# A change to a kernel

A Trainium2 kernel in Tile. Each change is traced through the code before it is run; then its result is given, and at the end why.

## The inputs

From the reference program:

~~~python
D_MODEL = 1024
BATCH = 1
SEQ = 1024
DEPTH = 1
DEC_BATCH = 8
DEC_SEQ = 8
PAST_LEN = 8192
PAGE_SIZE = 128
D_MIX = D_MODEL
D_A = D_MIX // 2
A_HEADS = 8
A_HEAD_DIM = D_A // A_HEADS
CHUNK = 128
D_B = D_MIX // 4
CONV_B = 31
D_C = D_MIX - D_A - D_B
CONV_C = 3
D_IN = 2 * D_A + 2 * D_B + 3 * D_C
D_FF = 4 * D_MODEL
EPS = 1e-6
kernel_name = "hybrid_chunkmlp_conformerconv_shortconv_step"
_first_inputs = setup_inputs
_narrow_inputs = setup_inputs
~~~

The reference program's inputs, by name, type and shape:

~~~text
x_prompt: float32 [1, 1024, 1024]
x_sample: float32 [8, 8, 1024]
state_conv_b: float32 [1, 8, 30, 256]
state_conv_c: float32 [1, 8, 2, 256]
norm1_g: float32 [1, 1024]
w_in: float32 [1, 1024, 2304]
a_ln_g: float32 [1, 512]
a_ln_b: float32 [1, 512]
a_ws: float32 [1, 8, 128, 128]
a_bias: float32 [1, 8, 128]
b_conv_w: float32 [1, 31, 256]
b_conv_b: float32 [1, 256]
b_ln_g: float32 [1, 256]
b_ln_b: float32 [1, 256]
c_conv_w: float32 [1, 3, 256]
w_out: float32 [1, 1024, 1024]
norm2_g: float32 [1, 1024]
w_ff1: float32 [1, 1024, 4096]
w_ff2: float32 [1, 4096, 1024]
norm_f_g: float32 [1024]
~~~

## The kernel

This version passes the check below. Parts that the changes do not touch are left out, as marked.

~~~python
from collections import deque
from contextlib import ExitStack
import concourse.bass as bass
import concourse.tile as tile
from concourse import mybir
from concourse._compat import with_exitstack
F32 = mybir.dt.float32
F32R = mybir.dt.float32r
AF = mybir.ActivationFunctionType
ALU = mybir.AluOpType
AX = mybir.AxisListType
P = 128
NT = 1088
NPR = 1024
CH = [(0, 384), (384, 384), (768, 320)]
KT = 8
CM = 384
EPS = 1e-6
RATE = 2.4
SEQ = list(range(26))
H = 272
G2 = 2 * H
PAD = 4
NCB = 30
NCC = 2
NSEQ = 8
TS = 8
GW = NCB + NPR + NSEQ * (NCB + TS)
XW = NCC + NPR + NSEQ * (NCC + TS)
C_G1, C_G2, C_GF, C_CB, C_LG, C_LB, C_WB, C_WC, C_AB = 0, 8, 16, 24, 26, 28, 30, 92, 98
NPAR = 102
@with_exitstack
def tile_trunk_step(ctx: ExitStack, tc: tile.TileContext, x, w, par, wst, wss, abias, lng, lnb, stb, stc,
                    y, nbp, ncp, nbs, ncs, nvs):
    nc = tc.nc
    pool = ctx.enter_context(tc.tile_pool(name="main", bufs=1))
    ring = ctx.enter_context(tc.tile_pool(name="ring", bufs=2))
    scr = ctx.enter_context(tc.tile_pool(name="scr", bufs=3))
    first = ctx.enter_context(ExitStack())
    psum = first.enter_context(tc.tile_pool(name="psum", bufs=8, space=bass.MemoryType.PSUM))
    dram = ctx.enter_context(tc.tile_pool(name="dram", bufs=1, space=bass.MemoryType.DRAM))
    ctx.enter_context(tc.manual_schedule())
    act, dve, gp, pe, sp = nc.scalar, nc.vector, nc.gpsimd, nc.tensor, nc.sync
    cnt = [0]
    def nm(s):
        cnt[0] += 1
        return f"{s}_{cnt[0]}"
    pairs = []
    def pair(i):
        return pairs[0].tile([P, 1024], F32, tag=f"pp{i % 4}", name=nm("pp"))
    turn = [0]
    at_bank = []
    def new_pair():
        turn[0] += 1
        return pair(turn[0])
    def bank():
        if pairs:
            return (pair(at_bank.pop(0)) if at_bank else new_pair())[:, :512]
        return psum.tile([P, 512], F32, tag="mm", name=nm("mm"))
    def scratch(dt=F32, n=CM):
        return scr.tile([P, CM], dt, tag="scr", name=nm("scr"))[:, :n]
    def f(ap):
        return ap.bitcast(F32)
    xr_dram = x.rearrange("(k p) t -> p k t", p=P)
    y_dram = y.rearrange("(k p) t -> p k t", p=P)
    parT = pool.tile([P, NPAR], F32, tag="par", name="parT")
    sp.dma_start(out=parT, in_=par)
    pexp = pool.tile([P, 13], F32, tag="pexp", name="pexp")
    means = pool.tile([P, 2], F32R, tag="means", name="means")
    mean1k = means[:, 0:1].to_broadcast([P, P])
    mean1k_f, mean256_f = (f(means[:, i:i + 1]).to_broadcast([P, P]) for i in range(2))
    rcmp = pool.tile([P, 34], F32, tag="rcmp", name="rcmp")
    rcol = pool.tile([P, 9], F32, tag="rcol", name="rcol")
    def pc(c, i):
        return parT[:, c + i:c + i + 1]
    def halves(a, hi, lo, lo_eng):
        act.activation(out=hi, in_=a, func=AF.Copy)
        lo_eng.tensor_tensor(out=lo, in0=a, in1=f(hi), op=ALU.subtract)
        return hi, lo
    def mean_rows(col, parts):
        n = parts[0].shape[1]
        st = bank()[:, :n]
        for i, a in enumerate(parts):
            pe.matmul(st, col, a, start=i == 0, stop=i == len(parts) - 1)
        return st
    def rstd_half(col, parts, tok, temp=scratch, how=None):
        n = tok[1]
        st = mean_rows(col, parts)
        sc = temp(F32, n)
        dve.transpose(out=sc, in_=st)
        return (how or rstd_pow)(tok, sc)
    def rstd_newton(tok, sc):
        t0, n = tok
        v = sc.rearrange("p (b j) -> p j b", j=32)
        m, r = v[:, 1], v[:, 2]
        y0 = rcmp[:, t0 // 32:(t0 + n) // 32]
        dve.tensor_scalar(out=m, in0=v[:, 0], scalar1=EPS, scalar2=None, op0=ALU.add)
        act.activation(out=r, in_=m, func=AF.Sqrt)
        dve.reciprocal(out=y0, in_=r)
        dve.tensor_tensor(out=r, in0=y0, in1=y0, op=ALU.mult)
        dve.scalar_tensor_tensor(out=r, in0=r, scalar=-0.5, in1=m, op0=ALU.mult, op1=ALU.mult)
        dve.scalar_tensor_tensor(out=y0, in0=r, scalar=1.5, in1=y0, op0=ALU.add, op1=ALU.mult)
    def rstd_pow(tok, sc):
        t0, n = tok
        b0, nb = t0 // 32, n // 32
        rc = rcmp[:, b0:b0 + nb]
        gp.tensor_scalar(out=rc, in0=sc[:, :n].rearrange("p (b j) -> p b j", j=32)[:, :, 0],
                         scalar1=EPS, scalar2=None, op0=ALU.add)
        gp.tensor_tensor(out=rc, in0=rc, in1=pexp[:, :nb], op=ALU.pow)
    def rstd_bcast(tok, out):
        t0, n = tok
        b0, nb = t0 // 32, n // 32
        dve.transpose(out=out.rearrange("p (b j) -> p b j", j=32),
                      in_=rcmp[:, b0:b0 + nb].unsqueeze(2).to_broadcast([P, nb, 32]))
    raws = {}
    wts = {}
    def load(i, tag="raw"):
        raws[i] = ring.tile([P, 1024], F32, tag=tag, name=nm("raw"))
        sp.dma_start(out=raws[i], in_=w[SEQ[i]])
    def split(i, lo_eng, hi_t=None, lo_t=None):
        raw = raws.pop(i)
        hi = ring.tile([P, 1024], F32R, tag="hi", name=nm("whi")) if hi_t is None else hi_t
        lo = ring.tile([P, 1024], F32R, tag="lo", name=nm("wlo")) if lo_t is None else lo_t
        act.activation(out=hi, in_=raw, func=AF.Copy)
        lo_eng.tensor_tensor(out=lo, in0=raw, in1=f(hi), op=ALU.subtract)
        wts[i] = (hi, lo)
    def mm3(ps, a, b, first, last, chain=False):
        (ah, al), (bh, bl) = a, b
        pe.matmul(ps, ah, bh, start=first, stop=False, skip_group_check=chain)
        pe.matmul(ps, ah, bl, start=False, stop=False, skip_group_check=chain)
        pe.matmul(ps, al, bh, start=False, stop=last, skip_group_check=chain)
    def hl(t, s):
        return t[0][:, s], t[1][:, s]
    xh = [pool.tile([P, NT], F32R, tag=f"ah{k}", name=f"xh{k}") for k in range(KT)]
    xl = [pool.tile([P, NT], F32R, tag=f"al{k}", name=f"xl{k}") for k in range(KT)]
    mix = pool.tile([P, 4, NT], F32, tag="cm", name="mix")
    rb = pool.tile([P, NT], F32, tag="rb", name="rb")
    XR = KT * CM
    bufA = pool.tile([P, 4352], F32, tag="cn", name="bufA")
    bufB = pool.tile([P, 4352], F32, tag="yh", name="bufB")
    bufV = pool.tile([P, 4352], F32R, tag="yl", name="bufV")
    wsS = pool.tile([P, 1088], F32R, tag="v", name="wsS")
# ... lines 143 to 156 left out
    wvh = [pool.tile([P, 1024], F32R, tag=f"yth{i}", name=f"wvh{i}") for i in range(4)]
    wvl = [pool.tile([P, 1024], F32R, tag=f"ytl{i}", name=f"wvl{i}") for i in range(4)]
    def x_load(c, k0, k1):
        t0, n = CH[c]
        sp.dma_start(out=xraw[c][:, k0:k1, :n], in_=xr_dram[:, k0:k1, t0:t0 + n])
    def x_split(c, k):
        t0, n = CH[c]
        src = xraw[c][:, k, :n]
        act.activation(out=xh[k][:, t0:t0 + n], in_=src, func=AF.Copy, scale=pc(C_G1, k))
        dve.scalar_tensor_tensor(out=xl[k][:, t0:t0 + n], in0=src, scalar=pc(C_G1, k),
                                 in1=f(xh[k][:, t0:t0 + n]), op0=ALU.mult, op1=ALU.subtract)
    def x_sq(c, k):
        n = CH[c][1]
        act.activation(out=xraw[c][:, k:k + 2, :n], in_=xraw[c][:, k:k + 2, :n], func=AF.Square)
    def x_sum(c):
        t0, n = CH[c]
        v = xraw[c]
        if c < 2:
            dve.tensor_reduce(out=rb[:, t0:t0 + n], in_=v[:, :, :n].rearrange("p k t -> p t k"), op=ALU.add, axis=AX.X)
            return
        return [lambda a=a, o=o: gp.tensor_tensor(out=o, in0=v[:, 0:a, :n] if a > 1 else v[:, 0, :n],
                                                  in1=v[:, a:2 * a, :n] if a > 1 else v[:, 1, :n], op=ALU.add)
                for a, o in ((4, v[:, 0:4, :n]), (2, v[:, 0:2, :n]), (1, rb[:, t0:t0 + n]))]
    def x_half(c):
        t0, n = CH[c]
        xpart[c] = halves(rb[:, t0:t0 + n], scratch(F32R, n), scratch(F32R, n), dve if c else gp)
    def x_stats(c):
        xpow[c] = rstd_half(mean1k, xpart.pop(c), CH[c], how=lambda tok, sc: lambda: rstd_pow(tok, sc))
    xpart = {}
    xpow = {}
    def x_rcol(c):
        t0 = CH[c][0]
        xpow.pop(c)()
        i0, b0 = 3 * c, t0 // 32
        for q in range(4):
            ps = slice(32 * q, 32 * q + 32)
            if c < 2:
                gp.tensor_copy(out=rcol[ps, i0:i0 + 3], in_=rcmp[ps, b0 + q:b0 + q + 9:4])
            else:
                gp.tensor_copy(out=rcol[ps, i0:i0 + 2], in_=rcmp[ps, b0 + q:b0 + q + 5:4])
                gp.tensor_copy(out=rcol[ps, i0 + 2:i0 + 3], in_=rcmp[ps, 30 + q:31 + q])
    VB = [0, 128, 256, 384, 512, 640, 768, 896, 960]
    vps = {}
    def v_mm(i, k):
        if i not in vps:
            vps[i] = bank()
        b = VB[i]
        s = slice(512 * (k % 2), 512 * (k % 2) + 512)
        mm3(vps[i], (xh[k][:, b:b + P], xl[k][:, b:b + P]), (wvh[k // 2][:, s], wvl[k // 2][:, s]),
            k == 0, k == KT - 1)
    def v_tile(i, mid=None, at=6):
        for k in range(KT):
            if k == at and mid:
                mid()
            v_mm(i, k)
    def v_gelu(i):
        r = i % 2
        vt, t = v32[r], bst[:, r]
        act.activation(out=vt, in_=vps.pop(i), func=AF.Gelu_apprx_tanh, scale=rcol[:, i:i + 1])
        dve.bn_stats(out=t[:, 0:6], in_=vt)
        dve.bn_aggr(out=t[:, 6:8], in_=t[:, 0:6])
        gp.tensor_scalar(out=t[:, 1:2], in0=t[:, 7:8], scalar1=EPS, scalar2=None, op0=ALU.add)
        gp.tensor_tensor(out=t[:, 1:2], in0=t[:, 1:2], in1=pexp[:, 0:1], op=ALU.pow)
        dve.scalar_tensor_tensor(out=vt, in0=vt, scalar=t[:, 6:7], in1=lngT, op0=ALU.subtract, op1=ALU.mult)
    def v_split(i):
        r = i % 2
        vt, t = v32[r], bst[:, r]
        act.activation(out=vh[r], in_=vt, func=AF.Copy, scale=t[:, 1:2])
        dve.scalar_tensor_tensor(out=vl[r], in0=vt, scalar=t[:, 1:2], in1=f(vh[r]), op0=ALU.mult, op1=ALU.subtract)
        if i == 8:
            dve.scalar_tensor_tensor(out=vt[64:128], in0=vt[64:128], scalar=t[64:128, 1:2], in1=lnbT[64:128],
                                     op0=ALU.mult, op1=ALU.add)
            sp.dma_start(out=nvs, in_=vt[64:128, :])
    def v_mix(i):
        r = i % 2
# ... lines 232 to 262 left out
    for kp in range(4):
        if kp == 0:
            raws[0] = ring.tile([P, 1024], F32, tag="raw", name="wv0")
            for k in range(2):
                sp.dma_start(out=raws[0][:, 512 * k:512 * k + 512], in_=w[0, :, 512 * k:512 * k + 512])
                x_load(0, k, k + 1)
        else:
# ... lines 270 to 273 left out
    wsr = ring.tile([P, 1024], F32, tag="raw", name="wsr")
    sp.dma_start(out=wsr, in_=wst)
    wsr2 = ring.tile([P, 1024], F32, tag="raw", name="wsr2")
    sp.dma_start(out=wsr2[64:128, :512], in_=wss)
    sp.dma_start(out=lngT, in_=lng.partition_broadcast(P))
    raw = raws.pop(0)
    for k in range(2):
        s = slice(512 * k, 512 * k + 512)
        dve.tensor_copy(out=wvh[0][:, s], in_=raw[:, s])
        (dve if k else gp).tensor_tensor(out=wvl[0][:, s], in0=raw[:, s], in1=f(wvh[0][:, s]), op=ALU.subtract)
# ... lines 284 to 318 left out
    for h in range(2):
        sp.dma_start(out=abT[64 * h:64 * h + 64], in_=abias[h].partition_broadcast(64))
    sp.dma_start(out=lnbT[64:128], in_=lnb.partition_broadcast(64))
    wv3 = wsr.rearrange("p (h t) -> p h t", h=8)
    gp.affine_select(out=wv3, in_=wv3, pattern=[[0, 8], [1, P]], channel_multiplier=-1, base=0,
                     compare_op=ALU.is_ge, fill=0.0)
    ws3 = wsr2[64:128, :512].rearrange("p (h t) -> p h t", h=8)
    gp.affine_select(out=ws3, in_=ws3, pattern=[[0, 8], [1, 64]], channel_multiplier=-1, base=0,
                     compare_op=ALU.is_ge, fill=0.0)
    act.activation(out=bufV[:, 2048:3072], in_=wsr, func=AF.Copy)
    gp.tensor_tensor(out=bufV[:, 3072:4096], in0=wsr, in1=f(bufV[:, 2048:3072]), op=ALU.subtract)
# ... lines 330 to 333 left out
    gp.tensor_tensor(out=wsS[64:128, 512:1024], in0=wsr2[64:128, :512], in1=f(wsS[64:128, 0:512]), op=ALU.subtract)
# ... lines 335 to 344 left out
        ps = bank()
# ... lines 346 to 381 left out
    for c in range(3):
        rstd_bcast(CH[c], rb[:, CH[c][0]:sum(CH[c])])
    bg = deque()
    credit = [0.0]
    def pop(n):
        credit[0] += n
        while credit[0] >= 1:
            credit[0] -= 1
            if bg:
                bg.popleft()()
            if bgs:
                bgs.popleft()()
    nxt = [4]
    lo_of = [gp]
    def ahead(j):
        if j + 1 < len(SEQ):
            split(j + 1, lo_of[0])
        if j + 3 < len(SEQ):
            load(j + 3)
    def job(body, now=True):
        j = nxt[0]
        nxt[0] += 1
        if now:
            ahead(j)
        body(wts.pop(j))
    def wsl(wt, k):
        return hl(wt, slice(P * k, P * k + P))
    def xs(c, k):
        t0, n = CH[c]
        return xh[k][:, t0:t0 + n], xl[k][:, t0:t0 + n]
    def in_job(evac, extra=None, npop=0):
        def body(wt):
            for c in range(3):
                t0, n = CH[c]
                ps = bank()
                for k in range(KT):
                    mm3(ps[:, :n], wsl(wt, k), xs(c, k), k == 0, k == KT - 1)
                if extra:
                    extra(c)
                evac(c, ps[:, :n], slice(t0, t0 + n), n)
                pop(npop)
        job(body)
    late = [lambda: (v_gelu(7), v_split(6), v_mix(5)), lambda: (v_gelu(8), v_split(7), v_mix(6)),
            lambda: (v_split(8), v_mix(7))]
    glu = gbuf = None
    accs = [None, None]
    stmp = []
    bgs = deque()
    def g_sl(ft, c):
        t0, n = CH[c]
        m = min(n, NPR - t0)
        out = [(slice(0, m), glu[:, ft, NCB + t0:NCB + t0 + m])]
        if t0 + n > NPR:
            out.append((slice(m, n), glu[:, ft, NCB + NPR:].rearrange("p (n t) -> p n t", n=NSEQ)[:, :, NCB:]))
        return out
    def x_sl(cx, ft, c):
        t0, n = CH[c]
        m = min(n, NPR - t0)
        out = [(slice(0, m), cx[:, ft, NCC + t0:NCC + t0 + m])]
        if t0 + n > NPR:
            out.append((slice(m, n), cx[:, ft, NCC + NPR:].rearrange("p (n t) -> p n t", n=NSEQ)[:, :, NCC:]))
        return out
    def shaped(ap, dst):
        return ap if len(dst.shape) == 2 else ap.rearrange("p (n t) -> p n t", n=NSEQ)
# ... lines 446 to 449 left out
        def tap(j):
            w, src, d = pc(C_WB, 31 * ft + j), glu[:, ft, j:j + NPR], dst[:, :NPR]
            if j:
                dve.scalar_tensor_tensor(out=d, in0=src, scalar=w, in1=d, op0=ALU.mult, op1=ALU.add)
            else:
                dve.tensor_scalar(out=d, in0=src, scalar1=w, scalar2=pc(C_CB, ft), op0=ALU.mult, op1=ALU.add)
        def tap_s(j):
            w, src = pc(C_WB, 31 * ft + j), smp[:, :, j:j + TS]
            if j:
                t = stmp[j % 4].rearrange("p (n t) -> p n t", n=NSEQ)
                act.activation(out=t, in_=src, func=AF.Copy, scale=w)
                gp.tensor_tensor(out=sd, in0=sd, in1=t, op=ALU.add)
            else:
                act.activation(out=sd, in_=src, func=AF.Identity, scale=w, bias=pc(C_CB, ft))
# ... lines 464 to 466 left out
    def make_glu():
        nonlocal glu, gbuf
        gbuf = pool.tile([P, 2 * GW + NT + 256], F32, tag="cn", name="gbuf")
        glu = gbuf[:, :2 * GW].rearrange("p (f t) -> p f t", f=2)
        accs[0] = gbuf[:, 2 * GW:2 * GW + NT]
        stmp.extend(gbuf[:, 2 * GW + NT + 64 * i:2 * GW + NT + 64 * i + 64] for i in range(4))
        stbd = stb.rearrange("(f p) n t -> p f n t", p=P)
        for ft in range(2):
            gp.memset(glu[:, ft, 0:NCB], 0.0)
            sp.dma_start(out=glu[:, ft, NCB + NPR:].rearrange("p (n t) -> p n t", n=NSEQ)[:, :, :NCB], in_=stbd[:, ft])
    def g_evac(ft):
        def ev(c, ps, s, n):
            sc = scratch()
            dve.tensor_tensor(out=sc[:, :n], in0=ps, in1=rb[:, s], op=ALU.mult)
            act.activation(out=sc[:, :n], in_=sc[:, :n], func=AF.Sigmoid)
            for m, d in g_sl(ft, c):
                gp.tensor_tensor(out=d, in0=shaped(sc[:, m], d), in1=shaped(rb[:, s][:, m], d), op=ALU.mult)
        return ev
    def a_evac(ft):
        def ev(c, ps, s, n):
            for m, d in g_sl(ft, c):
                dve.tensor_tensor(out=d, in0=shaped(ps[:, m], d), in1=d, op=ALU.mult)
        return ev
    ya = [None, None]
    yb = [None, None]
    yc = [None, None]
    def u_evac(ut):
        def ev(c, ps, s, n):
            sc = scratch()
            dve.tensor_tensor(out=sc[:, :n], in0=ps, in1=rb[:, s], op=ALU.mult)
            act.activation(out=sc[:, :n], in_=sc[:, :n], func=AF.Gelu_apprx_tanh)
            gp.tensor_tensor(out=sc[:, :n], in0=sc[:, :n], in1=mix[:, ut, s], op=ALU.mult)
            act.activation(out=ya[0][:, ut, s], in_=sc[:, :n], func=AF.Copy)
            gp.tensor_tensor(out=ya[1][:, ut, s], in0=sc[:, :n], in1=f(ya[0][:, ut, s]), op=ALU.subtract)
        return ev
    def g0_body(wt):
        done = []
        for c in range(3):
            t0, n = CH[c]
            ps = bank()
            for k in range(KT):
                mm3(ps[:, :n], wsl(wt, k), xs(c, k), k == 0, k == KT - 1)
            late[c]()
            done.append((c, ps[:, :n], slice(t0, t0 + n), n))
        make_glu()
        for a in done:
            g_evac(0)(*a)
    job(g0_body)
    in_job(a_evac(0), extra=lambda c: v_mix(8) if c == 0 else None)
    conv31(0)
    in_job(g_evac(1), npop=RATE)
    in_job(a_evac(1), npop=RATE)
    accs[1] = pool.tile([P, NT], F32, tag="v", name="acc1")
# ... lines 520 to 524 left out
    def tails(buf, hist, seq, smp):
        sp.dma_start(out=seq, in_=buf[:, :, NPR:NPR + hist])
        for ft in range(2):
            sp.dma_start(out=smp[:, ft],
                         in_=buf[:, ft, hist + NPR:].rearrange("p (n t) -> p n t", n=NSEQ)[:, :, TS:TS + hist])
    ya[0] = pool.tile([P, 4, NT], F32R, tag="yh", name="yah")
    ya[1] = pool.tile([P, 4, NT], F32R, tag="yl", name="yal")
# ... lines 532 to 535 left out
    CX = 2 * XW
    cbuf = pool.tile([P, CX + NT], F32, tag="cm", name="cbuf")
    cx = cbuf[:, :CX].rearrange("p (f t) -> p f t", f=2)
    c3 = [cbuf[:, CX:CX + NT], None]
    lnm, lnq = gbuf[:, 0:CM], gbuf[:, CM:2 * CM]
    stcd = stc.rearrange("(f p) n t -> p f n t", p=P)
    for ft in range(2):
        gp.memset(cx[:, ft, 0:NCC], 0.0)
        sp.dma_start(out=cx[:, ft, NCC + NPR:].rearrange("p (n t) -> p n t", n=NSEQ)[:, :, :NCC], in_=stcd[:, ft])
    yc[0] = [pool.tile([P, NT], F32R, tag=f"yth{2 + i}", name=f"ych{i}") for i in range(2)]
    yc[1] = [pool.tile([P, NT], F32R, tag=f"ytl{2 + i}", name=f"ycl{i}") for i in range(2)]
    def c_evac(ft):
        def ev(c, ps, s, n):
            sc = scratch()
            dve.tensor_tensor(out=sc[:, :n], in0=ps, in1=rb[:, s], op=ALU.mult)
            for m, d in x_sl(cx, ft, c):
                gp.tensor_tensor(out=d, in0=shaped(sc[:, m], d), in1=shaped(rb[:, s][:, m], d), op=ALU.mult)
        return ev
# ... lines 554 to 568 left out
    def b_evac(ft):
        def ev(c, ps, s, n):
            sc = scratch()
            gp.tensor_tensor(out=c3[0][:, s], in0=c3[0][:, s], in1=rb[:, s], op=ALU.mult)
            dve.tensor_tensor(out=sc[:, :n], in0=ps, in1=c3[0][:, s], op=ALU.mult)
            act.activation(out=yc[0][ft][:, s], in_=sc[:, :n], func=AF.Copy)
            (dve if ft else gp).tensor_tensor(out=yc[1][ft][:, s], in0=sc[:, :n], in1=f(yc[0][ft][:, s]), op=ALU.subtract)
        return ev
    yb[0] = [pool.tile([P, NT], F32R, tag=f"yth{i}", name=f"ybh{i}") for i in range(2)]
    yb[1] = [pool.tile([P, NT], F32R, tag=f"ytl{i}", name=f"ybl{i}") for i in range(2)]
    def ln_steps(c):
        t0, n = CH[c]
        s = slice(t0, t0 + n)
        def a():
            gp.tensor_tensor(out=lnm[:, :n], in0=accs[0][:, s], in1=accs[1][:, s], op=ALU.add)
        def b():
            st = mean_rows(mean256_f, [lnm[:, :n]])
            q = [lnq[:, :n], scratch(F32, n)]
            for ft in range(2):
                dve.tensor_tensor(out=accs[ft][:, s], in0=accs[ft][:, s], in1=st, op=ALU.subtract)
                act.activation(out=q[ft], in_=accs[ft][:, s], func=AF.Square)
            dve.tensor_tensor(out=q[0], in0=q[0], in1=q[1], op=ALU.add)
        def d():
            rstd_half(mean256_f, [lnq[:, :n]], CH[c])
        def e():
            bc = scratch()
            rstd_bcast(CH[c], bc[:, :n])
            for ft in range(2):
                dve.tensor_tensor(out=accs[ft][:, s], in0=accs[ft][:, s], in1=bc[:, :n], op=ALU.mult)
                act.activation(out=accs[ft][:, s], in_=accs[ft][:, s], func=AF.Silu, scale=pc(C_LG, ft),
                               bias=pc(C_LB, ft))
        def g():
            for ft in range(2):
                act.activation(out=yb[0][ft][:, s], in_=accs[ft][:, s], func=AF.Copy)
                dve.tensor_tensor(out=yb[1][ft][:, s], in0=accs[ft][:, s], in1=f(yb[0][ft][:, s]), op=ALU.subtract)
# ... lines 604 to 607 left out
    def ln_slot():
        if ln_slots:
            for i, c in ln_slots.pop(0):
                ln[c][i]()
    for ft in range(2):
        if ft:
            lo_of[0] = dve
            pop(len(bg) + 1)
            credit[0] = 0.0
            bg.extend([lambda: None] * PAD + [ln_slot] * 10)
        rate = 1 if ft else RATE
        in_job(c_evac(ft), npop=rate)
# ... lines 620 to 625 left out
    wo2 = [pool.tile([P, NT], F32R, tag=f"a{m}7", name=f"wo2{m}")[:, :1024] for m in "hl"]
    rb2 = pool.tile([P, NT], F32, tag="rb", name="rb2")
    first.close()
    pairs.append(ctx.enter_context(tc.tile_pool(name="pairs", bufs=1, space=bass.MemoryType.PSUM)))
    x2d = dram.tile([KT, P, NT], F32, tag="x2d", name="x2d")
    x2 = []
    def x2_load(tag):
        x2.append(pool.tile([P, 4, NT], F32, tag=tag, name=f"x2_{tag}"))
        x2_fill(len(x2) - 1, 0)
    def x2_fill(i, g):
        for k in range(4):
            a = (4 * i + k) * P
            sp.dma_start(out=x2[i][:, k, gs(g)], in_=x[a:a + P, gs(g)])
    def gs(g):
        return slice(G2 * g, G2 * g + G2)
    def both(ps, gr=(0, 1)):
        return ps.rearrange("p (g t) -> p g t", g=2)[:, gr[0]:gr[-1] + 1, :H]
    def halfs(a, gr=(0, 1)):
        return a.rearrange("p (g t) -> p g t", g=2)[:, gr[0]:gr[-1] + 1]
    OC = ((0, 288), (288, 256))
    def out_part(ps, wt, g, ks, first, last, cs=(0, 1)):
        for c in cs:
            o, n = OC[c]
            for k in ks:
                mm3(ps[:, 224 + o:224 + o + n], wsl(wt, k), hl(ysrc[k], slice(G2 * g + o, G2 * g + o + n)),
                    first and k == ks[0], last and k == ks[-1])
    def out_evac(fo, g, ps, first, cut=(0, G2)):
        o, n = cut
        s = slice(G2 * g + o, G2 * g + o + n)
        xx = x2[fo // 4][:, fo % 4, s]
        dve.tensor_tensor(out=xx, in0=ps[:, 224 + o:224 + o + n], in1=xx, op=ALU.add)
        sc = rb2[:, s] if first else (vv[0][:, G2 + o:G2 + o + n] if g else rb2[:, G2 + o:G2 + o + n])
        act.activation(out=sc, in_=xx, func=AF.Square)
        sp.dma_start(out=x2d[fo, :, s], in_=xx)
        if first:
            return lambda: None
        return lambda: dve.tensor_tensor(out=rb2[:, s], in0=rb2[:, s], in1=sc, op=ALU.add)
    npart = {}
    def norm_half(g, cut=(0, G2)):
        s = slice(G2 * g + cut[0], G2 * g + cut[0] + cut[1])
        npart[g, cut] = halves(rb2[:, s], ya[0][:, 0, s], ya[0][:, 1, s], dve)
    def stat_mm(parts, ps, cut, col=mean1k):
        for o, n in OC:
            if cut[0] <= o < cut[0] + cut[1]:
                for i, a in enumerate(parts):
                    pe.matmul(ps[:, 224 + o:224 + o + n], col, a[:, o - cut[0]:o - cut[0] + n],
                              start=i == 0, stop=i == len(parts) - 1)
    def stat_rest(g, ps, buf, cut):
        o, n = cut
        sc = buf[:, G2 * g + o:G2 * g + o + n]
        dve.transpose(out=sc, in_=ps[:, 224 + o:224 + o + n])
        rstd_newton((G2 * g + o, n), sc)
        rstd_bcast((G2 * g + o, n), sc)
    def norm_stat(g, ps, buf, cut=(0, G2)):
        stat_mm(npart[g, cut], ps, cut)
        stat_rest(g, ps, buf, cut)
    xops = [[], []]
    def xop(g, s):
        return xops[g][s]
    def y_slots():
        yt = [pool.tile([P, 4 * NT], F32R, tag=t, name=f"xb_{t}") for t in ("yh", "yl")]
        xops[1] += [(yt[i][:, o:o + NT], yt[i][:, o + NT:o + 2 * NT]) for i in range(2) for o in (0, 2 * NT)]
        xops[1] += [tuple(pool.tile([P, NT], F32R, tag=f"yt{m}{i}", name=f"xb{m}{i}") for m in "hl") for i in range(3)]
    def quart(a):
        return a.rearrange("p (k t) -> p k t", k=4)
    def xq(g, kh, th):
        t0 = G2 * g + H * th
        return x2[kh][:, :, t0:t0 + H]
    def x_norm(g, ks, c):
        a = slice(G2 * g + OC[c][0], G2 * g + OC[c][0] + OC[c][1])
        for k in ks:
            xx = x2[k // 4][:, k % 4, a]
            dve.scalar_tensor_tensor(out=xx, in0=xx, scalar=pc(C_G2, k), in1=rb2[:, a], op0=ALU.mult, op1=ALU.mult)
    XAT = [(0, 0), (1, 0), (1, 1), (0, 0), (0, 1), (1, 1), (1, 0)]
    def x_hi(g, s):
        act.activation(out=quart(xop(g, s)[0]), in_=xq(g, *XAT[s]), func=AF.Copy)
    def x_lo(g, s):
        hi, lo = xop(g, s)
        dve.tensor_tensor(out=quart(lo), in0=xq(g, *XAT[s]), in1=quart(f(hi)), op=ALU.subtract)
    def x_comb(g, out, a, b):
        dve.tensor_tensor(out=xq(g, *out), in0=xq(g, *a), in1=xq(g, *b), op=ALU.subtract)
# ... lines 707 to 725 left out
    wod = dram.tile([6, 2, P, 1024], F32, tag="wod", name="wod")
    wob = {}
    def out_keep(fo, wt):
        wob[fo] = wt
        for i in range(2):
            if fo < 6:
                sp.dma_start(out=wod[fo, i], in_=f(wt[i]))
    def out_fetch(fo, tags=None):
        wob[fo] = [ring.tile([P, 1024], F32R, tag=t, name=nm("wob")) for t in tags] if tags else wo2
        for i in range(2):
            sp.dma_start(out=f(wob[fo][i]), in_=wod[fo, i])
    w1d = dram.tile([7, P, 1024], F32, tag="w1d", name="w1d")
    w1raw = [pool.tile([P, NT], F32, tag=f"a{m}0", name=f"w1raw{m}")[:, :1024] for m in "hl"]
    w1tmp = pool.tile([P, NT], F32, tag="ah1", name="w1tmp")[:, :512]
    w1op = [pool.tile([P, NT], F32R, tag=t, name=f"w1op_{t}")[:, :1024] for t in ("al1", "ah2", "al2", "ah3", "al3", "ah4", "al4")]
    def w_load(j, raws_):
        for i in range(2):
            sp.dma_start(out=raws_[i], in_=w[26 + 2 * j + i])
    def w_sums(s, raws_, s2):
        a11, a12, a21, a22 = raws_[0][:, :512], raws_[0][:, 512:], raws_[1][:, :512], raws_[1][:, 512:]
        if s == 2:
            dve.tensor_tensor(out=a21, in0=a11, in1=a21, op=ALU.subtract)
            dve.tensor_tensor(out=s2, in0=a22, in1=a21, op=ALU.subtract)
        if s == 3:
            dve.tensor_tensor(out=a11, in0=s2, in1=a11, op=ALU.add)
            dve.tensor_tensor(out=a12, in0=a12, in1=s2, op=ALU.subtract)
    def w_parts(s, raws_, s2, op):
        a11, a12, a21, a22 = raws_[0][:, :512], raws_[0][:, 512:], raws_[1][:, :512], raws_[1][:, 512:]
        hi, lo = op[:, :512], op[:, 512:]
        src = [a11, a12, s2, a11, a21, a12, a22][s]
        act.activation(out=hi, in_=src, func=AF.Copy)
        dve.tensor_tensor(out=lo, in0=src, in1=f(hi), op=ALU.subtract)
    def w_prep(s, raws_, s2, op):
        w_sums(s, raws_, s2)
        w_parts(s, raws_, s2, op)
    def w1_prep(s):
        w_prep(s, w1raw, w1tmp, w1op[s])
        sp.dma_start(out=w1d[s], in_=f(w1op[s]))
    at_bank.extend((0, 3, 0))
    def out_first(wt):
        ps = new_pair()
        out_keep(len(held), wt)
        out_part(ps, wt, 0, [0, 1, 2, 3, 6, 7], True, False)
        if not held:
            split(nxt[0] + 1, dve, *wo2)
            load(nxt[0] + 3)
        held.append((wt, ps))
        pop((2, 1, 0)[len(held) - 1])
# ... lines 774 to 793 left out
    job(out_first, now=False)
    for i, (wt, ps) in enumerate(held):
        out_part(ps, wt, 0, [4, 5], False, True)
        if i == 0:
# ... lines 798 to 803 left out
    for fo, extra in zip(range(3, KT), ((), (0, 1), (2,), (3, 4), (5, 6))):
        job(out_job(fo, extra))
    vv.append(pool.tile([P, NT], F32, tag="v", name="vv"))
    todo = deque()
    xops[0] += [tuple(pool.tile([P, NT], F32R, tag=f"a{m}{i}", name=f"xa{m}{i}") for m in "hl") for i in range(7)]
    todo.extend(x_ops(0))
    def some(n):
        for _ in range(n):
            if todo:
                todo.popleft()()
    gd = [dram.tile([7, P, G2], F32, tag=f"gd{p}", name=f"gd{p}") for p in range(16)]
    grd = [dram.tile([7, 2, P, G2], F32, tag=f"gr{p}", name=f"gr{p}") for p in range(16)]
    SPLIT = (0, 3, 4, 5)
    wraw = [None, None]
    wslot = list(wo2)
    stemp = [None]
    UNITS = 32
    def unit_load(u):
        w_load(u, wraw[u % 2])
    def wop(u, s):
        v = wslot[s] if u < UNITS - 1 else last_slot(s)
        return v[:, :512], v[:, 512:]
    def prep(u, s):
        w_prep(s, wraw[u % 2], stemp[0], wslot[s] if u < UNITS - 1 else last_slot(s))
        if s == 6 and u + 2 < UNITS:
            unit_load(u + 2)
    ST = [0, 2, 4, 6, 8, 10, 12, 14, 1, 3, 5, 9, 11, 13, 15]
    stn = [13, 0]
    owner = {}
    def x2_slot(i):
        return x2[i // 8].rearrange("p k t -> p (k t)")[:, G2 * (i % 8):G2 * (i % 8) + G2]
    def stage_slot(u, key):
        n = stn[0 if u else 1]
        stn[0 if u else 1] += 1
        i = n % 15 if u else n // 2
        for h in (0, 1) if u else (n % 2,):
            assert owner.get((i, h), "") in done, (key, owner[i, h])
            owner[i, h] = key
        t = x2_slot(ST[i])
        return t if u else t[:, H * (n % 2):H * (n % 2) + H]
    done = {""}
    banks = {}
    stg = {}
    def ps_of(u, name):
        if (u, name) not in banks:
            banks[u, name] = pair(3 * u + "abcd".index(name))
        return banks[u, name]
    def chain(u, s, gr):
        return ("d", True) if (u, s, gr) == (0, 5, (1,)) else (CHAIN[s], OPENS[s])
    CHAIN = ["a", "c", "a", "b", "a", "b", "a"]
    OPENS = [True, True, False, True, False, False, False]
    def ff1_mm(u, s, gr):
        hi, lo = wop(u, s)
        name, opens = chain(u, s, gr)
        ps = ps_of(u, name)
        for g in gr:
            xh_, xl_ = xop(g, s)
            for k in range(4):
                c, t = slice(128 * k, 128 * k + 128), slice(H * k, H * k + H)
                mm3(ps[:, 512 * g:512 * g + H], (hi[:, c], lo[:, c]), (xh_[:, t], xl_[:, t]),
                    opens and k == 0, k == 3, not opens)
    def ff1_out(u, s, gr):
        ps = both(ps_of(u, chain(u, s, gr)[0]), gr)
        def slot(name, last=False):
            key = (u, name) if u else (u, name, gr[0])
            if key not in stg:
                stg[key] = stage_slot(u, key)
            if last:
                done.add(key)
            t = stg[key]
            return (t, halfs(t, gr)) if u else (t, t.rearrange("p (g t) -> p g t", g=1))
        def spill(name, d, last=False):
            t = slot(name, last)[0]
            sp.dma_start(out=d[:, H * gr[0]:H * gr[-1] + H], in_=t[:, H * gr[0]:H * gr[-1] + H] if u else t)
        def copy(name, func=AF.Copy):
            act.activation(out=slot(name)[1], in_=ps, func=func)
        def square(name, add, last=True):
            c = slot(name)[1]
            dve.tensor_tensor(out=c, in0=c if u == 0 else ps, in1=slot(add, last)[1], op=ALU.add)
            dve.scalar_tensor_tensor(out=c, in0=c, scalar=0.0, in1=c, op0=ALU.max, op1=ALU.mult)
        def part_hi(name, i):
            act.activation(out=slot(name + "h")[1].bitcast(F32R), in_=slot(name)[1], func=AF.Copy)
            spill(name + "h", grd[u][i, 0])
        def part_lo(name, i):
            c = slot(name)[1]
            dve.tensor_tensor(out=c.bitcast(F32R), in0=c, in1=slot(name + "h", True)[1], op=ALU.subtract)
            spill(name, grd[u][i, 1], True)
        def sub(out, a, b):
            dve.tensor_tensor(out=slot(out)[1], in0=slot(a)[1], in1=slot(b)[1], op=ALU.subtract)
        def combine():
            sub("t1", "g12", "g11")
            part_hi("t1", 3)
            sub("g12", "g22", "g12")
            part_hi("g12", 4)
            sub("t2", "g22", "t1")
            spill("t2", gd[u][2])
        def fourth():
            c = slot("g21")[1]
            dve.tensor_tensor(out=c, in0=c, in1=c, op=ALU.mult)
            spill("g21", gd[u][1])
            t4 = "u2" if u else "p5"
            sub(t4, "g21", "t2")
            spill(t4, gd[u][6], True)
            slot("g21", True)
            slot("t2", True)
        def twelve():
            if gr[0]:
                c = slot("p5")[1]
                dve.tensor_tensor(out=c, in0=c, in1=slot("p3")[1], op=ALU.add)
            square("g12", "p5", False)
        los = [lambda: part_lo("g11", 0), lambda: part_lo("g22", 5), lambda: part_lo("t1", 3), lambda: part_lo("g12", 4)]
        if u == 0:
            copy({0: "p0", 1: "g11", 3: "p3", 5: "p5", 2: "g12", 4: "g22", 6: "g21"}[s], AF.Relu if s == 6 else AF.Copy)
            if s == 6:
                later.extend([lambda: (square("g11", "p0"), part_hi("g11", 0)), twelve,
                              lambda: (square("g22", "p3"), part_hi("g22", 5)), combine, fourth] + los)
        elif s == 0:
            copy("p0")
        elif s == 1:
            square("g11", "p0")
            part_hi("g11", 0)
        elif s == 2:
            copy("u2")
        elif s == 3:
            copy("p3")
        elif s == 4:
            square("g22", "p3")
            part_hi("g22", 5)
        elif s == 5:
            square("g12", "u2", False)
            combine()
        else:
            copy("g21", AF.Relu)
            fourth()
            los[0]()
            at(now[0] + 1, lambda: (los[1](), los[2]()))
            at(now[0] + 2, los[3])
    later = deque()
    GS = []
    def g_slots():
        GS.extend(xops[1][:2])
        for i in range(2, 7):
            GS.extend((xops[0][i], xops[1][i]))
    def gop(b, s):
        return GS[(7 * b + s) % 12]
    def last_slot(s):
        return GS[(8, 8, 9, 9, 10, 10, 11)[s]][(0, 1, 0, 1, 0, 1, 0)[s]][:, :1024]
    def g_load(b, s):
        hi, lo = gop(b, s)
        for i in range(2):
            t = slice(G2 * i, G2 * i + G2)
            if s in SPLIT:
                sp.dma_start(out=f(hi)[:, t], in_=grd[2 * b + i][s, 0])
                sp.dma_start(out=f(lo)[:, t], in_=grd[2 * b + i][s, 1])
            else:
                sp.dma_start(out=f(lo)[:, t], in_=gd[2 * b + i][s])
    def g_split(b, s):
        if s not in SPLIT:
            hi, lo = gop(b, s)
            act.activation(out=hi, in_=f(lo), func=AF.Copy)
            dve.tensor_tensor(out=lo, in0=f(lo), in1=f(hi), op=ALU.subtract)
    acc0 = []
    def acc_new():
        acc0.extend(pool.tile([P, NT], F32, tag=t, name=f"acc_{t}") for t in ("ah0", "al0", "ah1", "al1"))
    def acc(fo):
        return acc0[fo] if fo < 4 else x2[1][:, fo - 4]
    TAGS = {"a": 0, "c": 2, "b": 2}
    def ps2(u, q, name, g0):
        key = (u, q, name, g0)
        if key not in banks:
            i = q if g0 and name == "b" else (2 * (u % 2) + TAGS[name] + q) % 4
            banks[key] = pair(i), i
        return banks[key][0]
    def ff2_mm(u, s, q, gr):
        b = (u - 16) // 2
        hi, lo = wop(u, s)
        gh, gl = gop(b, s)
        ps = ps2(u, q, CHAIN[s], gr[0] if len(gr) == 1 else 0)
        for g in gr:
            for i in range(2):
                c, t = slice(128 * (2 * i + q), 128 * (2 * i + q) + 128), slice(G2 * i + H * g, G2 * i + H * g + H)
                mm3(ps[:, 512 * g:512 * g + H], (hi[:, c], lo[:, c]), (gh[:, t], gl[:, t]), OPENS[s] and i == 0, i == 1, not OPENS[s])
    TO = [(0, 0), (0, 0), (0, 1), (1, 1), (1, 1), (0, 1), (1, 0)]
    NEW = [True, False, True, True, False, False, True]
    def ff2_out(u, s, q, gr):
        i, th = TO[s]
        ps = both(ps2(u, q, CHAIN[s], gr[0] if len(gr) == 1 else 0), gr)
        a = acc(2 * (u % 2) + q + 4 * i).rearrange("p (g h t) -> p h g t", g=2, h=2)[:, th, gr[0]:gr[-1] + 1]
        if u < 18 and NEW[s]:
            act.activation(out=a, in_=ps, func=AF.Copy)
        else:
            dve.tensor_tensor(out=a, in0=ps, in1=a, op=ALU.add)
    steps = [(0, s, (0,)) for s in range(7)] + [(0, s, (1,)) for s in (0, 1, 3, 5, 2, 4, 6)]
    steps += [(u, s, (0, 1)) for u in range(1, UNITS - 2) for s in range(7)]
    steps += [(u, s, (0,)) for u in (UNITS - 2, UNITS - 1) for s in range(7)]
    steps += [(u, s, (1,)) for u in (UNITS - 2, UNITS - 1) for s in (0, 1, 2, 4, 6)]
    steps += [(u, s, (1,)) for u in (UNITS - 2, UNITS - 1) for s in (3, 5)]
    first_use, last_use = {}, {}
    for i, (u, s, gr) in enumerate(steps):
        first_use.setdefault((u, s), i)
        last_use[u, s] = i
    beside = {}
    def at(i, job_):
        beside.setdefault(i, []).append(job_)
    LEAD = 6
    when = {}
    for u in range(UNITS):
        for s in range(7):
            if u == 0:
                i = -1
            elif u < UNITS - 1:
                i = max(last_use[u - 1, s] + 1, first_use[u, s] - LEAD, when[u - 1, 6])
            else:
                i = max(last_use[UNITS - 3, (2, 2, 3, 3, 4, 4, 5)[s]] + 1, first_use[u, 0] + (-10, -9, -8, -4, -3, -2, -1)[s])
            when[u, s] = max(i, when.get((u, s - 1), -1))
            if u == 1:
                at(last_use[0, s] + 1, lambda s=s: sp.dma_start(out=f(wslot[s]), in_=w1d[s]))
            elif u == UNITS - 1 and s == 3:
                at(when[u, s] - 1, lambda u=u, s=s: w_sums(s, wraw[u % 2], stemp[0]))
                at(when[u, s], lambda u=u, s=s: w_parts(s, wraw[u % 2], stemp[0], last_slot(s)))
            elif u:
                at(when[u, s], lambda u=u, s=s: prep(u, s))
    free = [0, 1, 2, 2, 3, 3, 4]
    for s in range(7):
        i = last_use[15, free[s]]
        at(i + 1, lambda s=s: g_load(0, s))
        at(i + 4, lambda s=s: g_split(0, s))
    for b in range(1, 8):
        i0 = first_use[14 + 2 * b, 0]
        for s in range(7):
            at(i0 + (1 + s if s < 5 else s + 4), lambda b=b, s=s: g_load(b, s))
            at(i0 + (5, 6, 8, 9, 11, 12, 14 if b < 7 else 15)[s], lambda b=b, s=s: g_split(b, s))
    for i in range(4):
        for u, fos in ((17, (0, 1, 4, 5)), (18, (2, 3, 6, 7))):
            at(first_use[u + 2 * i, 0] + 1, lambda fo=fos[i]: gp.dma_start(out=acc(fo), in_=x2d[fo], accum_op=ALU.add))
    fin = [None]
    tmps = [0]
    def tmp():
        tmps[0] += 1
        return x2_slot(tmps[0] % 8)
    def fin_sq(g, fo, cut=(0, G2)):
        s = slice(G2 * g + cut[0], G2 * g + cut[0] + cut[1])
        sc = fin[0][:, s] if fo == 0 else tmp()[:, :cut[1]]
        act.activation(out=sc, in_=acc(fo)[:, s], func=AF.Square)
        return sc
    def fin_add(g, fo, sc, cut=(0, G2)):
        s = slice(G2 * g + cut[0], G2 * g + cut[0] + cut[1])
        if fo:
            dve.tensor_tensor(out=fin[0][:, s], in0=fin[0][:, s], in1=sc, op=ALU.add)
    def fin_scale(g, fo, cut=(0, G2)):
        xx = acc(fo)[:, G2 * g + cut[0]:G2 * g + cut[0] + cut[1]]
        act.activation(out=xx, in_=xx, func=AF.Copy, scale=pc(C_GF, fo))
    def fin_half(g, cut=(0, G2)):
        s = slice(G2 * g + cut[0], G2 * g + cut[0] + cut[1])
        npart[g, cut] = halves(fin[0][:, s], *(v[:, s] for v in GS[0]), dve)
    def fin_out(g, fo, eng, q, cut=(0, G2)):
        s = slice(G2 * g + cut[0], G2 * g + cut[0] + cut[1])
        xx = acc(fo)[:, s]
        eng.tensor_tensor(out=xx, in0=xx, in1=fin[0][:, s], op=ALU.mult)
        q.dma_start(out=y_dram[:, fo, s], in_=xx)
    after = {}
    def then(i, job_):
        after.setdefault(i, []).append(job_)
    def fin_sqs(i, g, fos, cut=(0, G2), half=None):
        def sums():
            for fo, sc in zip(fos, scs):
                fin_add(g, fo, sc, cut)
            if half:
                fin_half(g, half)
        scs = []
        at(i, lambda: scs.extend(fin_sq(g, fo, cut) for fo in fos))
        at(i, lambda: [fin_scale(g, fo, cut) for fo in fos])
        then(i, sums)
    E = [first_use[UNITS - 1, 6] + 1, len(steps)]
    TH = [(0, H), (H, H)]
    CUT = [(0, 256), (256, 288)]
    for i, fos in [(-8, (0, 1)), (-7, (4, 5)), (-1, (2, 3)), (0, (6, 7))]:
        fin_sqs(E[0] + i, 0, fos, half=(0, G2) if i == 0 else None)
    for i, fos, t in [(2, (0, 1), 0), (5, (4, 5), 0), (7, (2, 3), 0), (10, (6, 7), 0), (11, (0, 1), 1), (12, (4, 5), 1)]:
        fin_sqs(E[0] + i + (t and fos[0] == 0), 1, fos, TH[t], half=CUT[0] if i == 10 else None)
    at(E[0] + 2, lambda: norm_stat(0, pair(banks[UNITS - 2, 0, "c", 1][1]), fin[0]))
    for fo in range(8):
        at(E[0] + 4 + fo, lambda fo=fo: fin_out(0, fo, gp, sp))
    def stat_tok(ps, parts, col, o=0, first=True, last=True):
        for i, a in enumerate(parts):
            pe.matmul(ps[:, o:o + a.shape[1]], col, a, start=first and i == 0, stop=last and i == len(parts) - 1)
    def stat_chain(g, ps, cut):
        t = (G2 * g + cut[0], cut[1])
        sc = fin[0][:, t[0]:t[0] + t[1]]
        dve.transpose(out=sc, in_=ps[:, :cut[1]])
        rstd_newton(t, sc)
        rstd_bcast(t, sc)
    def early():
        ps = pair(2)
        stat_tok(ps, npart[1, CUT[0]], mean1k)
        then(E[0] + 12, lambda: stat_chain(1, ps, CUT[0]))
        then(E[0] + 12, lambda: [fin_out(1, fo, gp, sp, CUT[0]) for fo in range(8)])
    at(E[0] + 12, early)
    last_sq = {}
    at(E[0] + 13, lambda: last_sq.update({fo: fin_sq(1, fo, TH[1]) for fo in (6, 7)}))
    at(E[0] + 13, lambda: [fin_scale(1, fo, TH[1]) for fo in (6, 7)])
    now = [0]
    def run(i):
        u, s, gr = steps[i]
        now[0] = i
        if u < 16:
            ff1_mm(u, s, gr)
        else:
            for q in range(2):
                ff2_mm(u, s, q, gr)
        for job_ in beside.pop(i, []):
            job_()
        if u < 16:
            ff1_out(u, s, gr)
        else:
            for q in range(2):
                ff2_out(u, s, q, gr)
        for job_ in after.pop(i, []):
            job_()
    def raw_first():
        wraw[0] = [ring.tile([P, 1024], F32, tag="raw", name=f"wraw{i}") for i in range(2)]
        unit_load(0)
    def slot_ring():
        wslot.append(ring.tile([P, 1024], F32R, tag="hi", name=nm("wsh")))
        wslot.append(ring.tile([P, 1024], F32R, tag="lo", name=nm("wsl")))
    rest = [lambda: out_fetch(1, ("hi", "lo")), lambda: out_fetch(2, ("hi", "lo")), raw_first,
            lambda: out_fetch(4, ("hi", "lo")), lambda: out_fetch(5, ("hi", "lo")), lambda: None, slot_ring]
    stemp[0] = vv[0][:, 0:512]
    norm_half(0)
    for i, fo in enumerate((6, 7, 0, 1, 2, 3, 4)):
        ps = new_pair()
        out_part(ps, wob[fo], 1, range(KT), True, True)
        if i == 0:
            norm_stat(0, new_pair(), rb2)
        if i == 6:
            some(len(todo))
            prep(0, 0)
            prep(0, 1)
            w_sums(2, wraw[0], stemp[0])
            w_sums(3, wraw[0], stemp[0])
        out_evac(fo, 1, ps, i == 0)()
        rest[i]()
        some(3)
    ps, st = [pair(2), pair(1)], pair(3)
    out_part(ps[0], wob[5], 1, range(KT), True, True, (0,))
    for s in (2, 3):
        w_parts(s, wraw[0], stemp[0], wslot[s])
    out_evac(5, 1, ps[0], False, OC[0])()
    norm_half(1, OC[0])
    out_part(ps[1], wob[5], 1, range(KT), True, True, (1,))
    stat_mm(npart[1, OC[0]], st, OC[0])
    add = out_evac(5, 1, ps[1], False, OC[1])
    stat_rest(1, st, rb2, OC[0])
    add()
    norm_half(1, OC[1])
    slot_ring()
    wslot.append(pool.tile([P, NT], F32R, tag="v", name="wsv")[:, :1024])
    y_slots()
    wraw[1] = [pool.tile([P, NT], F32, tag=f"yt{m}3", name=f"wrawo{m}")[:, :1024] for m in "hl"]
    g_slots()
    todo.extend(x_ops(1))
    prep(0, 4)
    for i in range(len(steps)):
        for _ in range({14: 5, 15: 4, 16: 3, 17: 3, 18: 3}.get(i, 0)):
            later.popleft()()
        if i == first_use[16, 0]:
            acc_new()
        if i == first_use[UNITS - 2, 0]:
            fin[0] = pool.tile([P, NT], F32, tag="rb", name="fin")
        run(i)
        if i == 0:
            prep(0, 5)
        elif i == 1:
            some(1)
            prep(0, 6)
            some(1)
            stat_mm(npart[1, OC[1]], st, OC[1])
            stat_rest(1, st, rb2, OC[1])
            stemp[0] = x2_slot(7)[:, :512]
            unit_load(3)
        else:
            some(2)
    ps = pair(3)
    o = G2 + CUT[1][0]
    stat_tok(ps, [fin[0][:, o:o + 288]], mean1k_f, last=False)
    for fo in (6, 7, 2, 3):
        sq = last_sq[fo] if fo in last_sq else fin_sq(1, fo, TH[1])
        stat_tok(ps, [sq], mean1k_f, 16, False, fo == 3)
    stat_chain(1, ps, CUT[1])
    for fo in (2, 3):
        fin_scale(1, fo, TH[1])
    for i, fo in enumerate((0, 1, 4, 5, 6, 7, 2, 3)):
        fin_out(1, fo, dve, act if i % 2 else sp, CUT[1])
_OUTS = [("y", (1024, NT)), ("nbp", (256, 30)), ("ncp", (256, 2)), ("nbs", (256, 8, 30)), ("ncs", (256, 8, 2)),
         ("nvs", (64, 512))]
def _layout(i):
    import numpy as np
    c = np.ascontiguousarray
    x = np.concatenate([i["x_prompt"].reshape(1024, 1024), i["x_sample"].reshape(64, 1024)], 0)
    w_in = i["w_in"][0]
    def cols(m):
        k, n = m.shape
        t = m.reshape(8, 128, n // 128, 128)
        return [t[:, :, j].transpose(1, 0, 2).reshape(128, 1024) for j in range(n // 128)]
    ws = []
    wv = w_in[:, 512:1024].reshape(4, 2, 128, 512)
    ws += [wv[j].transpose(1, 0, 2).reshape(128, 1024) for j in range(4)]
    u, a, g = cols(w_in[:, :512]), cols(w_in[:, 1024:1280]), cols(w_in[:, 1280:1536])
    b, cc, xx = cols(w_in[:, 1536:1792]), cols(w_in[:, 1792:2048]), cols(w_in[:, 2048:2304])
    ws += [g[0], a[0], g[1], a[1]] + u + [cc[0], xx[0], b[0], cc[1], xx[1], b[1]]
    ws += cols(i["w_out"][0])
    f1 = cols(i["w_ff1"][0])
    for j in range(16):
        ws += f1[2 * j:2 * j + 2]
    w2 = i["w_ff2"][0].reshape(8, 2, 2, 128, 2, 2, 2, 128)
    for b in range(8):
        for h in range(2):
            ws += [w2[b, :, :, :, o, h].transpose(2, 1, 0, 3, 4).reshape(128, 1024) for o in range(2)]
    def pp(v):
        return v.reshape(-1, 128).T
    par = [pp(i["norm1_g"][0]), pp(i["norm2_g"][0]), pp(i["norm_f_g"]), pp(i["b_conv_b"][0]), pp(i["b_ln_g"][0]),
           pp(i["b_ln_b"][0])]
    for m in (i["b_conv_w"][0], i["c_conv_w"][0]):
        par += [m[:, :128].T, m[:, 128:].T]
    par.append(pp(i["a_ln_b"][0]))
    a_ws = i["a_ws"][0]
    wss = np.zeros((8, 8, 8, 8, 8), np.float32)
    for n in range(8):
        wss[n, :, :, n] = a_ws[:, :8, :8].transpose(2, 0, 1)
    return {
        "x": c(x.T), "w": c(np.stack(ws)), "par": c(np.concatenate(par, 1)),
        "wst": c(a_ws.transpose(2, 0, 1).reshape(128, 1024)), "wss": c(wss.reshape(64, 512)),
        "abias": c(i["a_bias"][0].reshape(4, 2, 128).transpose(1, 0, 2)),
        "lng": c(i["a_ln_g"][0]), "lnb": c(i["a_ln_b"][0]),
        "stb": c(i["state_conv_b"][0].transpose(2, 0, 1)), "stc": c(i["state_conv_c"][0].transpose(2, 0, 1)),
    }
def _unlayout(r):
    y = r["y"].T
    return (y[:1024].reshape(1, 1024, 1024), y[1024:].reshape(8, 8, 1024), r["nbp"].T[None, None],
            r["ncp"].T[None, None], r["nbs"].transpose(1, 2, 0)[None], r["ncs"].transpose(1, 2, 0)[None],
            r["nvs"].reshape(1, 8, 8, 512))
def kernel(**inputs):
    import numpy as np
    import concourse.bacc as bacc
    from concourse.bass_utils import run_bass_kernel_spmd
    nc = bacc.Bacc("TRN2", target_bir_lowering=False, num_devices=1)
    arrays, args = {}, []
    for name, a in _layout({k: np.asarray(v) for k, v in inputs.items()}).items():
        arrays[f"in_{name}"] = a
        args.append(nc.dram_tensor(f"in_{name}", a.shape, mybir.dt.from_np(a.dtype), kind="ExternalInput").ap())
    for name, shape in _OUTS:
        args.append(nc.dram_tensor(f"out_{name}", shape, F32, kind="ExternalOutput").ap())
    with tile.TileContext(nc) as tc:
        tile_trunk_step(tc, *args)
    r = run_bass_kernel_spmd(nc, [arrays], core_ids=[0])
    return _unlayout({name: r.results[0][f"out_{name}"] for name, _ in _OUTS})
~~~

## The check

Each version is built for the chip and then run in the instruction-level simulator with its race detector on. The run must end, and the outputs must be finite and agree with the reference within bounds. A version can fail by a data race, a semaphore race, a deadlock, NaN or inf, wrong values, a read of memory that it has not written, or a refusal by the build. The simulator fills memory that was never written with NaN and refuses most reads of bytes that still belong to an earlier tile. Tile gives a tile its slot at its first write; tiles of one tag take their slots in the order in which the code first writes them, while other ready work may be reordered; a deadlock over slots is found when the kernel is built.

## Change 1, to the kernel above

~~~diff
--- before.py
+++ after.py
@@ -1041,14 +1041,17 @@
     def tmp():
         tmps[0] += 1
         return x2_slot(tmps[0] % 8)
+    TH = [(0, H), (H, H)]
+    def sum_from(cut):
+        return 4 if cut == TH[1] else 0
     def fin_sq(g, fo, cut=(0, G2)):
         s = slice(G2 * g + cut[0], G2 * g + cut[0] + cut[1])
-        sc = fin[0][:, s] if fo == 0 else tmp()[:, :cut[1]]
+        sc = fin[0][:, s] if fo == sum_from(cut) else tmp()[:, :cut[1]]
         act.activation(out=sc, in_=acc(fo)[:, s], func=AF.Square)
         return sc
     def fin_add(g, fo, sc, cut=(0, G2)):
         s = slice(G2 * g + cut[0], G2 * g + cut[0] + cut[1])
-        if fo:
+        if fo != sum_from(cut):
             dve.tensor_tensor(out=fin[0][:, s], in0=fin[0][:, s], in1=sc, op=ALU.add)
     def fin_scale(g, fo, cut=(0, G2)):
         xx = acc(fo)[:, G2 * g + cut[0]:G2 * g + cut[0] + cut[1]]
@@ -1075,12 +1078,11 @@
         at(i, lambda: [fin_scale(g, fo, cut) for fo in fos])
         then(i, sums)
     E = [first_use[UNITS - 1, 6] + 1, len(steps)]
-    TH = [(0, H), (H, H)]
     CUT = [(0, 256), (256, 288)]
     for i, fos in [(-8, (0, 1)), (-7, (4, 5)), (-1, (2, 3)), (0, (6, 7))]:
         fin_sqs(E[0] + i, 0, fos, half=(0, G2) if i == 0 else None)
-    for i, fos, t in [(2, (0, 1), 0), (5, (4, 5), 0), (7, (2, 3), 0), (10, (6, 7), 0), (11, (0, 1), 1), (12, (4, 5), 1)]:
-        fin_sqs(E[0] + i + (t and fos[0] == 0), 1, fos, TH[t], half=CUT[0] if i == 10 else None)
+    for i, fos, t in [(2, (0, 1), 0), (5, (4, 5), 0), (7, (2, 3), 0), (10, (6, 7), 0), (11, (4, 5), 1), (12, (0, 1), 1)]:
+        fin_sqs(E[0] + i, 1, fos, TH[t])
     at(E[0] + 2, lambda: norm_stat(0, pair(banks[UNITS - 2, 0, "c", 1][1]), fin[0]))
     for fo in range(8):
         at(E[0] + 4 + fo, lambda fo=fo: fin_out(0, fo, gp, sp))
@@ -1095,10 +1097,19 @@
         rstd_bcast(t, sc)
     def early():
         ps = pair(2)
-        stat_tok(ps, npart[1, CUT[0]], mean1k)
-        then(E[0] + 12, lambda: stat_chain(1, ps, CUT[0]))
-        then(E[0] + 12, lambda: [fin_out(1, fo, gp, sp, CUT[0]) for fo in range(8)])
-    at(E[0] + 12, early)
+        t = (G2, CUT[0][1])
+        sc = fin[0][:, t[0]:t[0] + t[1]]
+        stat_tok(ps, [sc], mean1k_f)
+        def pow_():
+            dve.transpose(out=sc, in_=ps[:, :t[1]])
+            rstd_pow(t, sc)
+        def outs():
+            rstd_bcast(t, sc)
+            for i, fo in enumerate((2, 0, 1, 4, 3, 6, 5, 7)):
+                fin_out(1, fo, gp if i % 2 == 0 or i > 5 else dve, sp, CUT[0])
+        then(E[0] + 11, pow_)
+        then(E[0] + 13, outs)
+    at(E[0] + 11, early)
     last_sq = {}
     at(E[0] + 13, lambda: last_sq.update({fo: fin_sq(1, fo, TH[1]) for fo in (6, 7)}))
     at(E[0] + 13, lambda: [fin_scale(1, fo, TH[1]) for fo in (6, 7)])
~~~

### Trace

1. Hunks, in order.
 - `TH` moves above `fin_sq`, and `sum_from(cut)` is new. `fin_sq` and `fin_add` now start the sum at fo 4 when the cut is `TH[1]`. Buffers: `fin[0]` and the `x2_slot` temporaries.
 - The second `TH` definition goes. The second-half squares become (4,5) at E+11 and (0,1) at E+12, and `half=CUT[0]` goes, so `npart[1, CUT[0]]` is never made.
 - `early` moves from E+12 to E+11. It runs an fp32 matmul on `fin[0]` into `pair(2)`, then `pow_` after E+11 and `outs` after E+13, the outputs shared by GpSimd and VectorE. It touches tag `pp2`, `rcmp`, `pexp`, `acc` and `y`.

2. The tail of `steps`, by hand. E = `first_use[31, 6] + 1` is the first group-1 step.
 - E+0..4: u30 with s = 0,1,2,4,6.
 - E+5..9: u31 with the same s.
 - E+10, E+11: u30 with s = 3, 5.
 - E+12, E+13: u31 with s = 3, 5. `len(steps)` is E+14.
 In `run`, `beside` jobs come after the matmuls but before `ff2_out`; `after` jobs come after `ff2_out`.

3. Is fo 4,5 complete in the second half at E+11? `TO[3]` and `TO[4]` are (1,1), and fo = 2*(u%2)+q+4i gives 4,5 for u30. s4 is at E+3 and s3 at E+10, whose `ff2_out` precedes the `beside` of E+11. No other s maps to (1,1). The squares and the following `fin_scale` see final sums.

4. Is fo 0,1 complete at E+12? `TO[2]` and `TO[5]` are (0,1): s2 at E+2, s5 at E+11. Its output is emitted before the `beside` of E+12. Had (0,1) stayed at E+11 it would have been too early, but the order was swapped, and that is why. fo 6,7 (s3 at E+12) are squared at E+13 and fo 2,3 (s5 at E+13) after the loop, both untouched.

5. Who first writes `fin[0]` in tokens 816..1087? `sum_from((272, 272))` is 4, so at E+11 `fin_sq` for fo 4 squares straight into it, and fo 5 goes to a temporary. `sums` after E+11 skips fo 4 and adds fo 5. At E+12 fo 0 is no longer the start: `fo == sum_from(cut)` is false, so fo 0 takes `tmp()` and `fin_add` adds it; likewise fo 1. At E+13 fo 6,7 take temporaries. No read of unwritten bytes and no overwrite.

6. Does the new rule disturb other cuts? Group 0 uses (0, 544) and `TH[0]` is (0, 272); neither equals (272, 272), so both start at 0. In group 0 fo 0 is at E-8, first. In `TH[0]` fo 0 is at E+2, first.

7. Temporaries. The second half used 1; 4,5; 6,7; 2,3 before, and uses 5; 0,1; 6,7; 2,3 now, seven in each case. With eight slots in rotation, the latest values still unread, fo 6,7, are followed only by 2,3 before the final matmuls. They are not reused early.

8. Is the input of `early` ready? It reads `fin[0][:, 544:800]`. Tokens 0..271 of group 1 are summed over fo 0,1 (E+2), 4,5 (E+5), 2,3 (E+7) and 6,7 (E+10). Check fo 6,7 at E+10: `TO[6]` = (1,0), u31 s6 at E+9. The last `fin_add` is in `after` of E+10, ahead of `early` in program order, so Tile orders the TensorE read behind it. All eight squares are included.

9. Is the dropped `fin_half` missed? `npart[1, CUT[0]]` was read only in the removed `stat_tok(ps, npart[1, CUT[0]], mean1k)`. The new call passes `[sc]` with `mean1k_f`. Both operands are fp32, the same pairing as the closing `stat_tok(ps, [fin[0][:, o:o + 288]], mean1k_f, last=False)`. 256 fp32 columns are 1024 bytes, under the one-bank output limit in the Trainium skill's PSUM page. `start` and `stop` are both true on the single matmul.

10. Is `pp2` free at E+11? From `ps2` with g0 = 1:
 - u30: a → 0,1; c → 2,3; b → 0,1.
 - u31: a → 2,3; c → 0,1; b → 0,1.
 So `pp2` holds u31's chain a from E+5 to E+9, last read by `ff2_out` at E+9. E+10 to E+13 use only tags 0 and 1. The new `pair(2)` at E+11 has only earlier accessors to await, and no later step returns to the old tile. The final code takes `pair(3)`, also last used at E+9. Distinct tags are distinct two-bank areas, so VectorE reading `pp2` while TensorE writes `pp0` meets no shared bank.

11. `pow_`. `early` appends to `after[E+11]` during `beside`; the pop comes later in the same `run`, so it fires, after the sums already listed. The transpose reads PSUM on VectorE and writes `sc`; it depends on the matmul, whose reading of `sc` is over by then. `rstd_pow((544, 256), sc)`: b0 = 17, nb = 8, `rcmp[:, 17:25]`, input [P, 8] after picking column 0 of each 32, `pexp[:, :8]` of 13. GpSimd touches SBUF only, as it must. The writer of `pexp` is in an omitted stretch, but `v_gelu` and `rstd_pow` use it as the exponent and no printed line rewrites it.

12. Do `rcmp` columns clash? Group 0's `rstd_newton` has (0, 544): columns 0..16. The last `stat_chain` has (800, 288): columns 25..33. Columns 17..24 are alone.

13. Are the values right? Every row of `ps` holds the same mean, so after the 32×32 block transpose column 32b of partition p holds token 32b + p%32. `rstd_bcast` transposes it back: token 32b+j in column 32b+j on all partitions. The power form carries the same EPS.

14. `outs` after E+13: `fo` runs over (2,0,1,4,3,6,5,7), each of 0..7 once. Engines are GpSimd at i = 0,2,4,6,7 and VectorE at 1,3,5. All `acc(fo)[:, 544:800]` are final (step 8) and scaled at E+2, E+5, E+7 or E+10. E+13 is the last index, so the list is still popped. VectorE operands start at partition 0, so the two-quadrant hazard on the Trainium skill's VectorE page does not arise.

15. Does holding `sc` from E+11 to E+13 expose it? Intervening writes to `fin[0]` are at 816..1087 (second half). The final matmul reads 800..1087, including 800..815 from the `TH[0]` sums, which `pow_` and `outs` leave alone. Disjoint.

16. Can waits close a cycle? TensorE holds at `stat_tok` for VectorE's additions of E+10, which need ScalarE squares of E+10 and outputs of E+9 and E+10. Those need matmuls issued before `stat_tok`. GpSimd's power waits for an earlier VectorE transpose, and the later VectorE broadcast waits for GpSimd. Every edge runs forward in emitted order.

17. Weighing. The riskiest new access is the `pair(2)` tile taken one step earlier; `i = q if g0 and name == "b"` keeps E+10 to E+13 off that tag. Next is the moved start of the second-half sum, closed by `sum_from` in both functions. No fault was found; the forecast is a pass, with leftover doubt about omitted lines and builder behaviour.

Verdict before the run: it passes the check (chance of passing: 91 in 100).

### Result

The version passed the check. It also gave the right result on a Trainium2 chip.

## Why change 1 passed

A near version read memory that it had not written, or went out of bounds:

~~~text
RuntimeError: Attempt to read data for sbuf tensor fin_10339 (id: 233) accessed memory that's potentially conflicting with
  - rb2_2336 (line 627, id: 152)
~~~

From that version to this one:

~~~diff
--- before.py
+++ after.py
@@ -1042,12 +1042,15 @@
         tmps[0] += 1
         return x2_slot(tmps[0] % 8)
+    TH = [(0, H), (H, H)]
+    def sum_from(cut):
+        return 4 if cut == TH[1] else 0
     def fin_sq(g, fo, cut=(0, G2)):
         s = slice(G2 * g + cut[0], G2 * g + cut[0] + cut[1])
-        sc = fin[0][:, s] if fo == 0 else tmp()[:, :cut[1]]
+        sc = fin[0][:, s] if fo == sum_from(cut) else tmp()[:, :cut[1]]
         act.activation(out=sc, in_=acc(fo)[:, s], func=AF.Square)
         return sc
     def fin_add(g, fo, sc, cut=(0, G2)):
         s = slice(G2 * g + cut[0], G2 * g + cut[0] + cut[1])
-        if fo:
+        if fo != sum_from(cut):
             dve.tensor_tensor(out=fin[0][:, s], in0=fin[0][:, s], in1=sc, op=ALU.add)
     def fin_scale(g, fo, cut=(0, G2)):
@@ -1076,5 +1079,4 @@
         then(i, sums)
     E = [first_use[UNITS - 1, 6] + 1, len(steps)]
-    TH = [(0, H), (H, H)]
     CUT = [(0, 256), (256, 288)]
     for i, fos in [(-8, (0, 1)), (-7, (4, 5)), (-1, (2, 3)), (0, (6, 7))]:
~~~

The place easiest to break is the start of the second-half sum of squares in `fin[0]`, tokens 816 to 1087. The change squares fo 4 and 5 first there, at E+11, and fo 0 and 1 at E+12. Whichever fo comes first must write `fin[0]` rather than add to it. `sum_from` returns 4 for `TH[1]`, so `fin_sq` puts the square of fo 4 directly into `fin[0]`, and `if fo != sum_from(cut):` skips its addition. fo 0 then takes a temporary and `fin_add` adds it, as it adds fo 5 and fo 1.

The near version differs only in this rule: it kept `if fo == 0` and `if fo:`. In the same order, fo 4 went to a temporary and `fin_add` read `in0=fin[0][:, s]` before anything had written those columns; the other cuts cover only tokens 0 to 815. The message fits. `fin` and `rb2` are both tiles of tag `rb` in a pool with `bufs=1`, so the unwritten bytes still belonged to `rb2`. The message names the tiles, not the instruction; the addition of fo 4 after E+11 is the likely one. Had the read been allowed, fo 0 at E+12 would have overwritten the sum of fo 4 and 5 (not run).

The deciding rule, first writer before any reader, comes from the code; the refusal comes from the message.

The trace in hindsight. Step 5 decided it, naming fo 4 as the first writer of tokens 816 to 1087 and the skipped addition; step 6 showed the other cuts still start at fo 0. The near version's message confirms that this was the live risk, though step 17 ranked it second to `pair(2)`.

Step 4 is false in "Had (0,1) stayed at E+11": before the change, `(t and fos[0] == 0)` added 1, so (0,1) ran at E+12, as it does now. What moved was (4,5), from E+12 to E+11.

Step 11 left the writer of `pexp` to omitted lines. The result settles that doubt and the `pair(2)` one for this version, and the chip run gave the right result.

To carry over. When the order of terms in a running sum changes, check that the term which writes instead of adding is still the first one issued for each column range, in both the writing and the adding function.
